# A change to a kernel

A Trainium2 kernel in raw Bass. Each change is traced through the code before it is run; then its result is given, and at the end why.

## The inputs

From the reference program:

~~~python
D_MODEL = 1024
BATCH = 1
SEQ = 512
DEPTH = 1
D_MIX = D_MODEL
DA_HEADS = 4
DA_HEAD_DIM = 64
DA_VAL_DIM = 2 * DA_HEAD_DIM
DA_QK = DA_HEADS * 2 * DA_HEAD_DIM
DA_WIDTH = DA_HEADS * DA_VAL_DIM
ML_HEADS = 4
ML_HEAD_DIM = (D_MIX - DA_WIDTH) // ML_HEADS
ML_WIDTH = ML_HEADS * ML_HEAD_DIM
ML_CONV = 4
ML_CHUNK = 64
IN_SPLITS = (DA_QK, DA_QK, DA_WIDTH, ML_WIDTH, ML_WIDTH, ML_WIDTH, ML_WIDTH, ML_HEADS, ML_HEADS)
N_IN = sum(IN_SPLITS)
MEM_LEN = 256
X_HEADS = 4
X_HEAD_DIM = D_MODEL // X_HEADS
N_GROUPS = 4
EXPERTS_PER_GROUP = 8
N_EXPERTS = N_GROUPS * EXPERTS_PER_GROUP
TOP_K = 2
D_EXPERT = 512
MOE_BLOCK = 128
Q_BLOCK = 128
ROPE_THETA = 10000.0
EPS = 1e-6
DEPTH_2 = 2
N_A = DEPTH_2 // 2
N_B = DEPTH_2 - N_A
CONV_CH = D_MODEL
CONV_W = 3
HEAD_DIM = 64
N_HEADS = D_MODEL // HEAD_DIM
N_KV_HEADS = 4
GROUP = N_HEADS // N_KV_HEADS
WINDOW = 128
BLOCK = 128
ROT_DIM = HEAD_DIM // 4
ROPE_THETA_2 = 500000.0
NEG_INF = -1e30
_drawn_inputs = setup_inputs
def setup_inputs(seed=0):
    out = dict(first_inputs(seed))
    for name, value in second_inputs(seed + 1).items():
        if name != "x":
            out[name + "_2"] = value
    return out
def setup_inputs(seed=0):
    import zlib
    import numpy as np
    out = dict(_drawn_inputs(seed))
    spreads = {}
    factors = {'ml_conv_b': 2.809,
     'ml_norm_g': 2.915,
     'norm_x_g': 4.585,
     'norm_mem_g': 5.724,
     'b_router_group': 3.744,
     'b_router_expert': 4.88,
     'ln_a_2': 2.677,
     'ln_kv_2': 8.0,
     'k_norm_2': 8.0,
     'ln_b_2': 8.0,
     'q_norm_2': 8.0,
     'sinks_2': 64.0}
    for name, (base, spread) in spreads.items():
        noise = np.random.default_rng([zlib.crc32(name.encode()), seed]).standard_normal(out[name].shape)
        drawn = base * np.exp(spread * noise) if base else spread * noise
        out[name] = jnp.asarray(drawn.astype(out[name].dtype))
    for name, factor in factors.items():
        out[name] = (out[name] * factor).astype(out[name].dtype)
    return out
~~~

## The kernel

This version passes the check below. Parts that the changes do not touch are left out, as marked.

~~~python
import math
from contextlib import ExitStack
import numpy as np
import concourse.bass as bass
from concourse import mybir
F32 = mybir.dt.float32
F32R = mybir.dt.float32r
BF16 = mybir.dt.bfloat16
I32 = mybir.dt.int32
U32 = mybir.dt.uint32
ALU = mybir.AluOpType
ACT = mybir.ActivationFunctionType
# ... lines 13 to 20 left out
HEADS = 4
# ... lines 22 to 42 left out
CONST_COLS = [("ident", P), ("mask_qk", P), ("mask_kq", P), ("rot", P), ("before", P), ("ones", P),
# ... lines 44 to 51 left out
def shape_constants():
# ... lines 53 to 57 left out
    put("ident", np.eye(P))
# ... lines 59 to 87 left out
def first_plan():
# ... lines 89 to 106 left out
    for h in range(HEADS + 1):
        if h < HEADS:
            plan.append((("m_row", h), "act"))
            plan += [(("ms", h, kb), "dve") for kb in range(NT)]
# ... lines 111 to 209 left out
        self.after = after
# ... lines 211 to 225 left out
        after = (by[last], emptied[last]) if last else None
# ... lines 227 to 234 left out
def build(nc, a, out):
# ... lines 236 to 240 left out
    with ctx:
# ... lines 242 to 266 left out
        small = sb("small", 1504)
# ... lines 268 to 276 left out
        ident = const("ident")
# ... lines 278 to 291 left out
        ss, ms, root, rstd = col(80), col(80), col(80), col(80)
# ... lines 293 to 563 left out
        def _(pool):
# ... lines 565 to 606 left out
            pool.wait_ge(bank_filled, U["ms", HEADS - 1, NT - 1].filled)
# ... lines 608 to 687 left out
        def _(pe):
# ... lines 689 to 696 left out
            def spin(o, n):
                for _ in range(n):
                    pe.matmul(o[:, 0:2 * P], ident, cst[:, 0:2 * P], start=True, stop=True)
# ... lines 700 to 744 left out
            def turn(us, name, src, ready):
                for k in range(KD):
                    o = fill(us, name, k)
                    for t in range(NT):
                        if k == 0:
                            pe.wait_ge(ready, t + 1)
                        last = pe.transpose(o[:, P * t:P * t + P], src[:, t, k:D:KD], ident)
# ... lines 752 to 777 left out
            for i in range(16 + 3):
# ... lines 779 to 794 left out
                if 2 <= i < 18:
# ... lines 796 to 798 left out
                    for kb in range(j % NT + 1):
                        last = pe.transpose(o[:, P * kb:P * kb + P], e_buf[:, j % 2, 0, P * kb:P * kb + P], ident)
# ... lines 801 to 810 left out
            for v, src in enumerate((g_bb, g_ex)):
                for t in range(NT):
                    last = pe.transpose(o[:, 16 * v + 4 * t:16 * v + 4 * t + 4], src[:, P * t:P * t + P],
                                        ident[0:HEADS, 0:HEADS])
# ... lines 815 to 819 left out
            def turn_y(m):
                o = fill(U, "y_t", m)
                pe.wait_ge(sem("y_rows_ready"), m + 1)
                for t in range(NT):
                    src = o_rows[:, t, m, :] if m < 4 else hm_rows[:, t, m - 4, :]
                    last = pe.transpose(o[:, P * t:P * t + P], src, ident)
                last.then_inc(bank_filled, 1)
            for h in range(HEADS + 1):
                if h < HEADS:
                    pe.matmul(fill(U, "m_row", h)[:, :], pick[:, P * h:P * h + P], g_M, start=True, stop=True)\
                      .then_inc(bank_filled, 1)
                    for kb in range(NT):
                        o = fill(U, "ms", h, kb)
# ... lines 833 to 837 left out
                if h >= 1:
                    for qb in range(NT):
                        o = fill(U, "mh", h - 1, qb)
                        wait_emptied(pe, U["ms", h - 1, qb])
# ... lines 842 to 863 left out
            wait_split(pe, chunk_no["wo1"], 0)
# ... lines 865 to 871 left out
            for k in range(KD // 2):
                o = fill(U, "mem_t", k)
                pe.wait_ge(sem("memn_ready"), MT)
                for kk in range(2):
                    for t in range(MT):
                        last = pe.transpose(o[:, MEM * kk + P * t:MEM * kk + P * t + P],
                                            mem_rows[:, t, 2 * k + kk:D:KD], ident)
                last.then_inc(bank_filled, 1)
            wait_split(pe, chunk_no["wo1"], 1)
# ... lines 881 to 892 left out
            for i in range(16 + 4):
# ... lines 894 to 898 left out
                if 2 <= i < 18:
# ... lines 900 to 902 left out
                    for kt in range(MT):
                        last = pe.transpose(o[:, P * kt:P * kt + P], xe[:, j % 4, P * kt:P * kt + P], ident)
# ... lines 905 to 914 left out
            def turn_x2(t):
                pe.wait_ge(sem("x2n_ready"), t + 1)
                for b in range(2):
                    o = fill(U, "x2_t", t, b)
                    for k in range(4):
                        last = pe.transpose(o[:, P * k:P * k + P], xn2[:, t, 4 * b + k:D:KD], ident)
# ... lines 921 to 956 left out
            def turn_rows(q, b):
                for k in range(4):
                    last = pe.transpose(bank[b][:, P * k:P * k + P], xg[q][:, k:512:4], ident)
# ... lines 960 to 971 left out
            def turn_gated(b):
                for k in range(4):
                    last = pe.transpose(bank[4 + b][:, SLOTS * k:SLOTS * k + SLOTS], gg[b][0:SLOTS, k:512:4],
                                        ident[0:SLOTS, 0:SLOTS])
# ... lines 976 to 1038 left out
            def turn_x4(t):
                for b in range(2):
# ... lines 1041 to 1045 left out
                    for k in range(4):
                        last = pe.transpose(o[:, P * k:P * k + P], y_back[t][:, 0, 4 * b + k:D:KD], ident)
# ... lines 1048 to 1072 left out
            def turn_tile(t):
                pe.wait_ge(sem("x5n_ready"), t + 1)
                for b in range(2):
                    o = fill(V, "x5_t", t, b)
                    for k in range(4):
                        last = pe.transpose(o[:, P * k:P * k + P], xn5[:, t % 2, 4 * b + k:D:KD], ident)
# ... lines 1079 to 1113 left out
            for g in range(WKV):
                o = fill(V, "k_t", g)
                for t in range(NT):
                    last = pe.transpose(o[:, P * t:P * t + P], k_dup[:, t, P * g:P * g + P], ident)
                last.then_inc(bank_filled, 1)
            pe.wait_ge(sem("q2_ready"), 1)
            for p in range(8):
                o = fill(V, "q_t", p)
                for t in range(NT):
                    last = pe.transpose(o[:, P * t:P * t + P], q_rows[:, t, P * p:P * p + P], ident)
# ... lines 1124 to 1133 left out
            for i in range(16 + 4):
# ... lines 1135 to 1149 left out
                if 3 <= i < 19:
# ... lines 1151 to 1153 left out
                    for kt in window_tiles(j):
                        o = fill(V, "wp", j, kt)
                        for q in range(4):
                            c0 = P * (kt - (nb == 0))
                            last = pe.transpose(o[:, P * q:P * q + P], wS[:, j % 4, q, c0:c0 + P], ident)
# ... lines 1159 to 1178 left out
        def _(act):
# ... lines 1180 to 1194 left out
            def roots(c0, c1):
                rooted[0] += 1
                act.wait_ge(sem("ms_ready"), rooted[0])
                act.activation(root[:, c0:c1], ms[:, c0:c1], ACT.Sqrt).then_inc(sem("root_ready"), 1)
            def high_parts(*names):
                for name in names:
                    for h in range(2):
                        high_half(name, h)
            def high_half(name, h):
                g = 2 * chunk_no[name] + h
                act.wait_ge(w_loaded[g % 4], 16 * (g // 4 + 1))
                if g >= 4:
                    wait_half_read(act, g - 4)
                hi, raw = quarter(g, True), quarter(g, False)
                if name in chunk_gain:
                    gain = chunk_gain[name]
                    for k in range(4):
                        last = act.activation(r32(hi[:, k, :]), raw[:, k, :], ACT.Copy,
                                              scale=gain[:, 4 * h + k:4 * h + k + 1])
                else:
                    last = act.activation(r32(hi), raw, ACT.Copy)
                last.then_inc(w_high_ready, 1)
# ... lines 1217 to 1222 left out
            act.activation(root[:, 79:80], ms[:, 79:80], ACT.Sqrt)
            for t in range(NT):
                act.wait_ge(sem(f"x_loaded{t}"), 16)
                sums(x_rows, t, t, xn[:, t, :])
                roots(t, t + 1)
            act.wait_ge(sem("consts_loaded"), 32)
            for k in range(KD):
                o = filled(U["x_t", k])
                act.activation(r32(hT[:, k, :]), o[:, :], ACT.Copy, scale=g_mix[:, k:k + 1])\
                   .then_inc(sem("high_ready"), 1)
                act.wait_ge(w_loaded[k // 4], 16)
                lo, hi = (quarter(k // 4, high)[:, k % 4, :] for high in (False, True))
                act.activation(r32(hi), lo, ACT.Copy).then_inc(sem("dq_high_ready"), 1)
            high_parts("dk")
            for j in range(HEADS):
                o = filled(U["qk", j])
                act.activation(qkT[:, j, :], o[:, :], ACT.Copy).then_inc(done, 1)
            act.wait_ge(sem("gate_abs_ready"), 1)
            act.activation(g_ex, g_l, ACT.Exp).then_inc(act_step, 1)
            act.wait_ge(act_step, 1)
            act.activation(g_l, g_ex, ACT.Ln, bias=1.0).then_inc(sem("gate_log_ready"), 1)
            act.wait_ge(sem("lam_sum_ready"), 1)
            act.activation(lam_s[:, 2:4], lam_s[:, 0:2], ACT.Exp).then_inc(sem("lam_exp_ready"), 1)
            high_parts("dv")
            for j in range(HEADS, 2 * HEADS):
                o = filled(U["qk", j])
                act.activation(qkT[:, j, :], o[:, :], ACT.Copy).then_inc(done, 1)
            high_parts("mq")
            for t in range(NT):
                o = filled(U["dv", t])
                act.activation(dv_rows[:, t, :], o[:, :], ACT.Copy).then_inc(done, 1)
            act.wait_ge(sem("qk_rotated"), 2 * HEADS)
            for i in range(16 + 3):
                if i < 16 and i % 4 == 0:
                    high_parts(("mk", "mv", "mo", "wo0")[i // 4])
                if i < 16:
                    h, qb = divmod(i, NT)
                    n = P * (qb + 1)
                    act.wait_ge(sem("da_max_ready"), i + 1)
                    if i >= 2:
                        act.wait_ge(bank_filled, U["da_t", i - 2].filled)
                    for m in range(2):
                        c = 2 * (i % 2) + m
                        o = filled(U["ds", i, m])
                        act.activation(e_buf[:, i % 2, m, 0:n], o[:, 0:n], ACT.Exp, bias=neg[:, c:c + 1],
                                       scale=DA_DIM ** -0.5, accum_out=zsum[:, c:c + 1]).then_inc(done, 1)
                    if i < 8:
                        o = filled(U["proj", i])
                        act.activation(mqkT[:, i, :], o[:, :], ACT.Copy).then_inc(done, 1)
                    elif i >= 12:
                        o = filled(U["proj", i])
                        act.activation(moT[:, i - 12, :], o[:, :], ACT.Copy).then_inc(done, 1)
                if i >= 3:
                    j = i - 3
                    h, qb = divmod(j, NT)
                    o = filled(U["do", j])
                    act.activation(o_rows[:, qb, h, :], o[:, 0:P], ACT.Copy).then_inc(act_step, 1)
                    act.wait_ge(act_step, 2 + j)
                    act.activation(o[:, 0:P], o[:, 0:P], ACT.Square, accum_out=ss[:, 32 + j:33 + j]).then_inc(done, 1)
                if i == 13:
                    act.wait_ge(sem("conv_done"), 8)
                    for m in range(8):
                        act.activation(mqkT[:, m, :], mqkT[:, m, :], ACT.Silu).then_inc(sem("silu_ready"), 1)
            def high_y(m):
                o = filled(U["y_t", m])
                act.activation(r32(yT[:, m, :]), o[:, :], ACT.Copy, scale=g_sub_s).then_inc(sem("high_ready"), 1)
            wait_emptied(act, U["gates_t",])
            act.activation(em, mT, ACT.Exp, scale=-1.0).then_inc(sem("em_ready"), 1)
            for h in range(HEADS):
                o = filled(U["m_row", h])
                act.wait_ge(sem("diag_ready"), h + 1)
                for kb in range(NT):
                    n = NT * h + kb
                    if n >= 2:
                        wait_emptied(act, U[("ms",) + divmod(n - 2, NT)])
                    bias = bT[:, 4 * kb + h:4 * kb + h + 1]
                    if kb < NT - 1:
                        rest = act.activation(d_buf[:, n % 2, P:SEQ - P * kb], o[:, P * kb + P:SEQ], ACT.Exp, bias=bias)
                        if kb == NT - 2:
                            rest.then_inc(done, 1)
                    act.activation(d_buf[:, n % 2, 0:P], arg_diag[:, h % 2, P * kb:P * kb + P], ACT.Exp,
# ... lines 1304 to 1318 stand in the diff
            roots(48, 64)
            act.wait_ge(sem("mem_loaded"), 16)
            for t in range(MT):
                sums(mem_rows, t, NT + t)
            for m in range(4, 8):
                wait_emptied(act, U["y_t", m])
                act.activation(r32(yT[:, m, :]), lowT[:, m, :], ACT.Copy).then_inc(sem("high_ready"), 1)
            roots(NT, NT + MT)
            high_parts("xk0")
            act.wait_ge(sem("more_loaded"), 16 * 8)
            for k in range(KD // 2):
                o = filled(U["mem_t", k])
                for kk in range(2):
                    last = act.activation(r32(memT[:, 2 * k + kk, :]), o[:, MEM * kk:MEM * kk + MEM], ACT.Copy,
                                          scale=g_mem[:, 2 * k + kk:2 * k + kk + 1])
                last.then_inc(sem("high_ready"), 1)
            for t in range(NT):
                wait_emptied(act, U["wo", 1, t])
                sums(x_rows, t, 8 + t)
            roots(8, 8 + NT)
            high_parts("xk1")
            for m in range(8):
                if m == 4:
                    high_parts("xv0")
                o = filled(U["xk", m])
                act.activation(xkT[:, m, :], o[:, 0:MEM], ACT.Copy).then_inc(done, 1)
            high_cols(U, "x1_t", g_x)
            high_parts("xv1")
            for n in range(2):
                if n == 1:
                    high_parts("xq0")
                for t in range(MT):
                    o = filled(U["xv", n, t])
                    act.activation(xv_rows[:, t, 512 * n:512 * n + 512], o[:, :], ACT.Copy).then_inc(done, 1)
            high_parts("xq1")
            for m in range(8):
                if m == 4:
                    high_parts("xw0")
                    act.activation(root[:, 79:80], ms[:, 79:80], ACT.Exp)
                o = filled(U["xq", m])
                act.activation(xqT[:, m, :], o[:, :], ACT.Copy, scale=1.0 / 16).then_inc(done, 1)
            for i in range(16 + 4):
                if i in (4, 8):
                    high_half("xw1", i // 8)
                if i < 16:
                    o = filled(U["xs", i])
                    act.wait_ge(sem("xmax_ready"), i + 1)
                    if i >= 4:
                        act.wait_ge(bank_filled, U["xp", i - 4].filled)
                    c = i % 8
                    act.activation(xe[:, i % 4, :], o[:, 0:MEM], ACT.Exp, bias=neg[:, c:c + 1],
                                   accum_out=zsum[:, c:c + 1]).then_inc(done, 1)
                if cross_out(i):
                    h, d = cross_out(i)
                    o = filled(U["xo", h, d])
                    act.activation(r32(yT[:, 2 * h + d, :]), o[:, :], ACT.Copy).then_inc(sem("high_ready"), 1)
            for t in range(NT + 1):
                if t < NT:
                    wait_emptied(act, U["xw", 1, t])
                    sums(x_rows, t, 12 + t, spare2[:, t % 2, :])
                if t >= 1:
                    o = filled(U["x2_t", t - 1, 0])
                    act.activation(hT[:, 0:4, P * t - P:P * t], o[:, :].rearrange("p (k q) -> p k q", k=4), ACT.Copy)\
                       .then_inc(done, 1)
                if t < NT:
                    roots(12 + t, 13 + t)
            act.wait_ge(sem("dif_ready"), 1)
            act.activation(pexp[:, :, 0:GROUPS + 1], dif[:, :, 0:GROUPS + 1], ACT.Exp).then_inc(sem("pexp_ready"), 1)
            h_done, g_turned = sem("h_done"), sem("g_turned")
            def silu(b):
                return act.activation(sil[b][SLOTS:P, :], bank[2 + b][0:SLOTS, :], ACT.Silu)
            def gated_cols(b):
                return act.activation(gT[b], bank[4 + b][:, 0:4 * SLOTS].rearrange("p (k s) -> p k s", k=4), ACT.Copy)
            def pair(i, first=False):
                for b in range(2):
                    e = 2 * i + b
                    act.wait_ge(h_done, e + 1)
                    if not first:
                        act.wait_ge(sem("g_ready"), e - 1)
                    silu(b).then_inc(sem("silu_e_ready"), 1)
# ... lines 1399 to 1416 left out
            act.activation(root[:, 79:80], ms[:, 79:80], ACT.Sqrt)
# ... lines 1418 to 1470 left out
            for t in range(NT):
# ... lines 1472 to 1474 left out
                if t >= 1:
                    high_tile(t - 1)
                    if t == 1 or t == 3:
                        high_half("kv", t // 2)
            high_half("q0", 0)
            high_tile(NT - 1)
            high_half("q0", 1)
# ... lines 1482 to 1501 left out
            high_half("wb0", 0)
# ... lines 1503 to 1505 left out
            high_half("wb0", 1)
# ... lines 1507 to 1521 left out
            for i in range(16 + 5):
                if i < 16:
# ... lines 1524 to 1527 left out
                    for hh in range(2):
                        o = filled(V["ws", i, hh])
                        for pr in range(2):
                            q = 2 * hh + pr
                            c = 8 * (i % 2) + q
                            last = act.activation(wS[:, i % 4, q, 0:n], o[:, n * pr:n * pr + n], ACT.Exp,
# ... lines 1534 to 1536 left out
                    act.activation(stat[:, 16 + c:20 + c], stat[:, c:c + 4], ACT.Exp).then_inc(sem("w_exp_ready"), 1)
# ... lines 1538 to 1547 left out
        def _(dve):
# ... lines 1549 to 1555 left out
            def rstds(n_sums, spans):
# ... lines 1557 to 1560 left out
                for c0, c1, width in spans:
                    last = dve.tensor_scalar(ms[:, c0:c1], ss[:, c0:c1], 1.0 / width, EPS, ALU.mult, ALU.add)
                last.then_inc(sem("ms_ready"), 1)
                dve.wait_ge(sem("root_ready"), ms_total[0])
                own(dve.reciprocal(rstd[:, spans[0][0]:spans[-1][1]], root[:, spans[0][0]:spans[-1][1]]))
# ... lines 1566 to 1579 left out
            dve.memset(ms[:, 79:80], 1.0).then_inc(sem("one_ready"), 1)
# ... lines 1581 to 1587 left out
            for s in range(2):
                own(dve.tensor_scalar(r32(w_gates_split[s]), ident[:, 0:GATE_M].unsqueeze(1).to_broadcast([P, KD, GATE_M]),
# ... lines 1590 to 1614 left out
            own(dve.tensor_tensor_scan(g_a_sum, g_f, g_min, 0.0, ALU.add, ALU.add))
            own(dve.tensor_tensor(g_bb, g_i, g_a_sum, ALU.subtract))
            own(dve.tensor_tensor_scan(g_M, g_min, g_bb, 0.0, ALU.add, ALU.max))
            dve.tensor_tensor(g_ex, g_M, g_a_sum, ALU.add).then_inc(sem("gates_ready"), 1)
            dve.wait_ge(sem("lam_exp_ready"), 1)
            own(dve.tensor_tensor(neg_lam, lam_s[:, 3:4], lam_s[:, 2:3], ALU.subtract))
            own(dve.tensor_scalar(neg_lam, neg_lam, -LAM_INIT, None, ALU.add))
            for j in range(2 * HEADS):
                o = filled(U["qk_rot", j])
                dve.tensor_tensor(rope_tmp, o[:, :], sinT, ALU.mult).then_inc(done, 1)
                own(dve.tensor_tensor(qkT[:, j, :], qkT[:, j, :], cosT, ALU.mult))
                dve.tensor_tensor(qkT[:, j, :], qkT[:, j, :], rope_tmp, ALU.add).then_inc(sem("qk_rotated"), 1)
                dve.wait_ge(sem("qk_rotated"), j + 1)
            def conv(j):
                wait_emptied(dve, U["proj", j])
                w = lambda tap: conv_w[:, KD * tap + j:KD * tap + j + 1]
                acc = conv_tmp[:, j % 2, :]
                own(dve.tensor_scalar(acc, convT[:, j, 0:SEQ], w(0), conv_b[:, j:j + 1], ALU.mult, ALU.add))
                for tap in range(1, CONV1 - 1):
                    own(dve.scalar_tensor_tensor(acc, convT[:, j, tap:tap + SEQ], w(tap), acc, ALU.mult, ALU.add))
                dve.scalar_tensor_tensor(mqkT[:, j, :], mqkT[:, j, :], w(CONV1 - 1), acc, ALU.mult, ALU.add)\
                   .then_inc(sem("conv_done"), 1)
            dve.wait_ge(sem("pads_zero"), 2)
            for i in range(16 + 2):
                if i < 16:
                    h, qb = divmod(i, NT)
                    n = P * (qb + 1)
                    c = 2 * (i % 2)
                    for m in range(2):
                        o = filled(U["ds", i, m])
                        last = dve.tensor_tensor(o[:, n - P:n], o[:, n - P:n], const("mask_qk"), ALU.add)
                    own(last)
                    for m in range(2):
                        last = dve.tensor_reduce(mx[:, c + m:c + m + 1], bank[U["ds", i, m].bank][:, 0:n], AX.X, ALU.max)
                    own(last)
                    dve.tensor_scalar(neg[:, c:c + 2], mx[:, c:c + 2], -(DA_DIM ** -0.5), None, ALU.mult)\
                       .then_inc(sem("da_max_ready"), 1)
                if 1 <= i <= 16:
                    j = i - 1
                    h, qb = divmod(j, NT)
                    n, c = P * (qb + 1), 2 * (j % 2)
                    wait_emptied(dve, U["ds", j, 1])
                    own(dve.reciprocal(rz[:, c:c + 2], zsum[:, c:c + 2]))
                    own(dve.tensor_tensor(rz[:, c + 1:c + 2], rz[:, c + 1:c + 2], neg_lam, ALU.mult))
                    e0, e1 = e_buf[:, j % 2, 0, 0:n], e_buf[:, j % 2, 1, 0:n]
                    own(dve.tensor_scalar(e0, e0, rz[:, c:c + 1], None, ALU.mult))
                    dve.scalar_tensor_tensor(e0, e1, rz[:, c + 1:c + 2], e0, ALU.mult, ALU.add)\
                       .then_inc(sem("da_ready"), 1)
                    if i in CONV_AT:
                        conv(CONV_AT[i])
                if 8 <= i < 12:
                    o = filled(U["proj", i])
                    dve.tensor_copy(mv_rows[:, i - 8, :, 0:P], o[:, :].rearrange("p (h d) -> p h d", h=HEADS))\
                       .then_inc(done, 1)
                if i >= 2:
                    j = i - 2
                    h, qb = divmod(j, NT)
                    n = P * (qb + 1)
                    o = filled(U["da_t", j])
                    if j >= 2:
                        dve.wait_ge(bank_filled, U["do", j - 2].filled)
                    dve.tensor_copy(daT[:, j % 2, 0:qb + 1, :], o[:, 0:n].rearrange("p (k q) -> p k q", q=P))\
                       .then_inc(done, 1)
            o = filled(U["gates_t",])
            dve.tensor_copy(bmT, o[:, 0:32]).then_inc(done, 1)
            wait_emptied(dve, U["do", 15])
            ms_total[0] += 1
            dve.tensor_scalar(ms[:, 32:48], ss[:, 32:48], 1.0 / P, EPS, ALU.mult, ALU.add).then_inc(sem("ms_ready"), 1)
            def normalise_o(m):
                if m == 0:
                    dve.wait_ge(sem("root_ready"), ms_total[0])
                    own(dve.reciprocal(rstd[:, 32:48], root[:, 32:48]))
                v = o_rows[:, :, m, :]
                r = rstd[:, 32 + 4 * m:36 + 4 * m].unsqueeze(2).to_broadcast([P, NT, P])
                dve.tensor_tensor(v, v, r, ALU.mult).then_inc(sem("y_rows_ready"), 1)
            def low_y(m):
                o = filled(U["y_t", m])
                wait_high()
                dve.scalar_tensor_tensor(r32(lowT[:, m, :]), o[:, :], g_sub_s, r32_read(yT[:, m, :]), ALU.mult,
                                         ALU.subtract).then_inc(done, 1)
# ... lines 1695 to 1706 stand in the diff
                    n = SEQ - P * kb
                    dve.scalar_tensor_tensor(sdT[:, h % 2, kb, P * kb:SEQ], o[:, P * kb:SEQ], float(P) ** -0.5,
                                             d_buf[:, (NT * h + kb) % 2, 0:n], ALU.mult, ALU.mult).then_inc(done, 1)
            def head_rows(h):
                for qb in range(NT):
                    o = filled(U["mh", h, qb])
                    last = dve.tensor_copy(den[:, qb:qb + 1], o[:, P:P + 1])
                own(last)
                own(dve.scalar_tensor_tensor(size, den, -1.0, den, ALU.mult, ALU.max))
                own(dve.tensor_tensor(size, size, em[:, h:4 * NT:4], ALU.max))
                own(dve.reciprocal(recip, size))
# ... lines 1718 to 1723 stand in the diff
                own(last)
                for qb in range(NT):
# ... lines 1726 to 1742 stand in the diff
                if h == 2:
                    low_y(0)
                    low_y(1)
            own(dve.tensor_scalar(ss[:, 48:64], mv[:, 1:32:2], float(P), None, ALU.mult))
            rstds(0, [(48, 64, P)])
            for h in range(HEADS):
                for t in range(NT):
                    c = NT * h + t
                    last = dve.tensor_scalar(hm_rows[:, t, h, :], hm_rows[:, t, h, :], mv[:, 2 * c:2 * c + 1],
                                             rstd[:, 48 + c:49 + c], ALU.subtract, ALU.mult)
                last.then_inc(sem("y_rows_ready"), 1)
            for m in range(4, 8):
                o = filled(U["y_t", m])
                dve.wait_ge(sem("sig_ready"), m - 3)
                dve.scalar_tensor_tensor(lowT[:, m, :], o[:, :], g_ml[:, m - 4:m - 3], moT[:, m - 4, :],
                                         ALU.mult, ALU.mult).then_inc(done, 1)
            for m in range(4, 8):
                wait_high()
                dve.tensor_tensor(r32(lowT[:, m, :]), lowT[:, m, :], r32_read(yT[:, m, :]), ALU.subtract)\
                   .then_inc(sem("y_low_ready"), 1)
            rstds(MT, [(NT, NT + MT, D)])
            for t in range(MT):
                dve.tensor_scalar(mem_rows[:, t, :], mem_rows[:, t, :], rstd[:, NT + t:NT + t + 1], None, ALU.mult)\
                   .then_inc(sem("memn_ready"), 1)
            def add_row(name, n, t):
                o = filled(U[name, n, t])
                v = x_rows[:, t, 512 * n:512 * n + 512]
                dve.tensor_tensor(v, o[:, :], v, ALU.add).then_inc(done, 1)
            dve.wait_ge(sem("x_again"), 16 * NT)
            for t in range(NT):
                add_row("wo", 0, t)
            dve.wait_ge(sem("more_loaded"), 16 * 8)
            for k in range(KD // 2):
                o = filled(U["mem_t", k])
                wait_high()
                for kk in range(2):
                    j = 2 * k + kk
                    last = dve.scalar_tensor_tensor(r32(mem_lo[:, j, :]), o[:, MEM * kk:MEM * kk + MEM], g_mem[:, j:j + 1],
                                                    r32_read(memT[:, j, :]), ALU.mult, ALU.subtract)
                last.then_inc(done, 1)
            for t in range(NT):
                add_row("wo", 1, t)
            rstds(NT, [(8, 8 + NT, D)])
            normalise(8, sem("x1n_ready"))
            low_cols(U, "x1_t", g_x)
            for i in range(16 + 5):
                if i < 16:
                    o = filled(U["xs", i])
                    c = i % 8
                    dve.tensor_reduce(neg[:, c:c + 1], o[:, 0:MEM], AX.X, ALU.max, negate=True)\
                       .then_inc(sem("xmax_ready"), 1)
                if 1 <= i <= 16:
                    j = i - 1
                    c = j % 8
                    wait_emptied(dve, U["xs", j])
                    own(dve.reciprocal(rz[:, c:c + 1], zsum[:, c:c + 1]))
                    dve.tensor_scalar(xe[:, j % 4, :], xe[:, j % 4, :], rz[:, c:c + 1], None, ALU.mult)\
                       .then_inc(sem("xp_ready"), 1)
                if cross_out(i - 1):
                    h, d = cross_out(i - 1)
                    o = filled(U["xo", h, d])
                    wait_high()
                    dve.tensor_tensor(r32(lowT[:, 2 * h + d, :]), o[:, :], r32_read(yT[:, 2 * h + d, :]),
                                      ALU.subtract).then_inc(done, 1)
                if 2 <= i < 18:
                    j = i - 2
                    h, t = divmod(j, NT)
                    o = filled(U["xp", j])
                    if h >= 2 and t == 0:
                        dve.wait_ge(bank_filled, U["xo", h - 2, 1].filled)
                    dve.tensor_copy(pT[:, h % 2, :, P * t:P * t + P], o[:, 0:MEM].rearrange("p (k q) -> p k q", q=P))\
                       .then_inc(done, 1)
            for t in range(NT):
                add_row("xw", 0, t)
            dve.wait_ge(sem("router_loaded"), 32)
            dve.tensor_tensor(router_w, router_w, g_ffn.unsqueeze(2).to_broadcast([P, KD, GROUPS + EXPERTS]), ALU.mult)\
               .then_inc(sem("router_scaled"), 1)
            for t in range(NT + 2):
                if t < NT:
                    add_row("xw", 1, t)
# ... lines 1823 to 1990 left out
            def normalise_x4(t):
                c = 16 + 2 * t
                dve.wait_ge(sem("ss_ready"), summed + (3, 4, 6, 8)[t])
                own(dve.tensor_scalar(ms[:, c:c + 1], ss[:, 16 + t:17 + t], 1.0 / D, EPS, ALU.mult, ALU.add))
                own(dve.tensor_scalar(ms[:, c + 1:c + 2], ss[:, 20 + t:21 + t], 1.0 / D, None, ALU.mult))
                dve.scalar_tensor_tensor(ms[:, c + 1:c + 2], ms[:, c:c + 1], EPS, ms[:, c + 1:c + 2], ALU.mult, ALU.add)\
# ... lines 1997 to 1999 left out
                own(dve.reciprocal(rstd[:, c:c + 2], root[:, c:c + 2]))
# ... lines 2001 to 2069 left out
            own(dve.tensor_copy(ident16, ident))
# ... lines 2071 to 2201 left out
~~~

## The check

Each version is built for the chip and then run in the instruction-level simulator with its race detector on. The run must end, and the outputs must be finite and agree with the reference within bounds. A version can fail by a data race, a semaphore race, a deadlock, NaN or inf, wrong values, a read of memory that it has not written, or a refusal by the build. The simulator fills memory that was never written with NaN and refuses most reads of bytes that still belong to an earlier tile.

## Change 1, to the kernel above

~~~diff
--- before.py
+++ after.py
@@ -1304,15 +1304,16 @@
                                    bias=bias).then_inc(sem("d_ready"), 1)
                 if h == 0:
                     roots(32, 48)
+                    act.activation(root[:, 78:79], ms[:, 78:79], ACT.Exp)
                 elif h == 1:
                     high_half("wo1", 0)
                 elif h == 2:
                     high_y(0)
                     high_y(1)
-                    high_half("wo1", 1)
                 else:
                     high_y(2)
                     high_y(3)
+                    high_half("wo1", 1)
             wait_emptied(act, U["proj", 15])
             for m in range(HEADS):
                 act.activation(moT[:, m, :], moT[:, m, :], ACT.Sigmoid).then_inc(sem("sig_ready"), 1)
@@ -1695,12 +1696,13 @@
             dve.wait_ge(sem("em_ready"), 1)
             mv, bn = stat[:, 0:32], stat[:, 32:56]
             den, size, recip = (stat[:, 56 + NT * n:56 + NT * (n + 1)] for n in range(3))
-            def weighted_scores(h):
+            def diagonal(h):
                 o = filled(U["m_row", h])
                 dve.tensor_tensor(arg_diag[:, h % 2, :].rearrange("p (k q) -> p k q", k=NT),
                                   o[:, :].rearrange("p (k q) -> p k q", k=NT),
                                   const("mask_kq").unsqueeze(1).to_broadcast([P, NT, P]), ALU.add)\
                    .then_inc(sem("diag_ready"), 1)
+            def weighted_scores(h):
                 for kb in range(NT):
                     o = filled(U["ms", h, kb])
                     dve.wait_ge(sem("d_ready"), NT * h + kb + 1)
@@ -1718,6 +1720,7 @@
                 for qb in range(NT):
                     dve.tensor_scalar(hm_rows[:, qb, h, :], bank[U["mh", h, qb].bank][:, 0:P], recip[:, qb:qb + 1], None,
                                       ALU.mult).then_inc(done, 1)
+            def head_stats(h):
                 for qb in range(NT):
                     wait_emptied(dve, U["mh", h, qb])
                     last = dve.bn_stats(bn[:, 6 * qb:6 * qb + 6], hm_rows[:, qb, h, :])
@@ -1726,17 +1729,22 @@
                     c = NT * h + qb
                     last = dve.bn_aggr(mv[:, 2 * c:2 * c + 2], bn[:, 6 * qb:6 * qb + 6])
                 own(last)
+            diagonal(0)
             for h in range(HEADS + 1):
                 if h < HEADS:
                     weighted_scores(h)
-                if h == 0:
-                    normalise_o(0)
-                    normalise_o(1)
                 if h == 3:
                     low_y(2)
                     low_y(3)
                 if h >= 1:
                     head_rows(h - 1)
+                if h + 1 < HEADS:
+                    diagonal(h + 1)
+                if h == 0:
+                    normalise_o(0)
+                    normalise_o(1)
+                if h >= 1:
+                    head_stats(h - 1)
                 if h == 1:
                     normalise_o(2)
                     normalise_o(3)
~~~

### Trace

1. Hunks in order.
 - Act, h==0: adds `act.activation(root[:, 78:79], ms[:, 78:79], ACT.Exp)` after `roots(32, 48)`; touches column 78 of `ms` and `root`, no semaphore.
 - Act: `high_half("wo1", 1)` moves from the end of h==2 to the end of h==3; touches `w_high_ready`, `w_loaded`.
 - DVE: the `arg_diag` write becomes `diagonal(h)`, incrementing `diag_ready`.
 - DVE: the `bn_stats`/`bn_aggr` part becomes `head_stats(h)`.
 - DVE loop: `diagonal(0)` first; `diagonal(h + 1)` after `head_rows(h - 1)`; `normalise_o(0)`, `normalise_o(1)` and the statistics come after that.

2. New Exp: who writes `ms[:, 78]` before it? `ss, ms, root, rstd = col(80), ...` are slices of `small`. Writes to `ms` before h==0 that are printed: `dve.memset(ms[:, 79:80], 1.0)`, covering column 79 alone; `rstds`, whose spans follow the sums (x tiles in 0 to 3); and `ms[:, 32:48]` just before. The `roots(32, 48)` wait on `ms_ready` covers the write of those columns. Later writes include 48:64, 4:6, 8:12, 12 to 15, and 16 to 23 in `normalise_x4`. None of these is column 78. `act.activation(root[:, c0:c1], ms[:, c0:c1], ACT.Sqrt)` writes `root`, not `ms`.

3. Could the neighbour's convention cover it? The other table-warming lines all read `ms[:, 79:80]`: the first Sqrt, the Exp in the xq loop and the later Sqrt. That column has its own memset and `one_ready`. A slice `78:79` does not include column 79. Lines 1566 to 1579 and parts of the pool block are left out, so a wider memset there cannot be excluded. The printed lines give column 78 no writer, and a memset for 79 alone argues against a wider one. The read meets NaN fill in memory never written.

4. Is the new instruction otherwise legal? It is a [128,1] SBUF input and output on ScalarE, scale and bias default. The Trainium skill's "ScalarE: Activation LUTs" gives a cost for each switch of table set, which explains the Exp warming after Sqrt. It raises no `done`, so the counts for PSUM release stay.

5. Moved `high_half("wo1", 1)`: does the order of `w_high_ready` change? Before: wo1 half 0 (h==1), half 1 (h==2), then xk0 after the loop. After: half 0 (h==1), half 1 (h==3), xk0. Same order. PE's `wait_split(pe, chunk_no["wo1"], 1)` comes after the `mem_t` transposes, past the loop; `high_y(2)` waits `y_t` 2, whose PE fill waits `y_rows_ready`. No printed path makes it need half 1. Pool's interleaving is left out.

6. `diagonal` reordered: is `arg_diag` overwritten early? Buffer is `h % 2`. `diagonal(1)` writes slot 1, first use. `diagonal(2)` writes slot 0 after `weighted_scores(1)`. Act's slot 0 reads for head 0 end with `d_ready` 4, and `weighted_scores(0)` waited for `NT * 0 + 3 + 1` = 4. `diagonal(3)` writes slot 1 after `weighted_scores(1)` waited for 8. The semaphore waits close this.

7. Is `m_row` released before DVE has read it? Act's `done` for `m_row` follows `act.wait_ge(sem("diag_ready"), h + 1)`. Diagonals still go 0,1,2,3, so value h+1 means head h. Closed.

8. Deadlock: `diagonal(1)` waits for `m_row` 1 before `normalise_o(0)` raises `y_rows_ready`. PE order is m_row 0, ms(0,*), anything at lines 842 to 863, then m_row 1. If `turn_y(0)` stood in iteration 0, a cycle would arise; those lines are left out. DVE takes `low_y(0)` only at h==2, after `head_rows(1)`, which does not point to iteration 0. At h==1, `diagonal(2)` follows `head_rows(0)`, whose `mh` units PE fills before m_row 2. At h==3 no `diagonal` is called, and at h==4 none either. No cycle is shown.

9. DVE `done` order: before, ws(h), low_y(2),(3) at h==3, head_rows, low_y(0),(1) at h==2. After, the same; neither `diagonal` nor `head_stats` raises it. `head_stats(h)` keeps `wait_emptied(dve, U["mh", h, qb])` before reading `hm_rows`, and runs before the next `head_rows`, so `recip` is not rewritten before its readers have completed. `own(last)` stays on both groups. Closed.

10. Weighing: the DVE reordering and the weight move keep their buffers and counts, with one possible cycle behind unprinted lines. The Exp at h==0 reads `ms[:, 78:79]`, which no printed line writes, on every schedule. It should be met first, as a read of memory never written; its NaN result goes only to `root` column 78, so the read itself is the fault rather than wrong output. The remaining doubt is an unprinted wider memset.

Verdict before the run: it reads memory that it has not written, or goes out of bounds (chance of passing: 14 in 100).

### Result

The version read memory that it had not written, or went out of bounds.

~~~text
RuntimeError: Attempt to read data for sbuf tensor small (id: 32) accessed memory that's uninitialized
~~~

## Trying a fix

Steps 2 and 3 found this fault: the tensor `small` of the message holds `ms`, and the added Exp reads `ms[:, 78:79]`, which no printed line writes. The repair must give it a written source; column 79 has `dve.memset(ms[:, 79:80], 1.0)` and serves the other warming lines.

~~~diff
--- before.py
+++ after.py
@@ -1305,5 +1305,5 @@
                 if h == 0:
                     roots(32, 48)
-                    act.activation(root[:, 78:79], ms[:, 78:79], ACT.Exp)
+                    act.activation(root[:, 79:80], ms[:, 79:80], ACT.Exp)
                 elif h == 1:
                     high_half("wo1", 0)
~~~

Column 79 is set once by the memset before this read, and the first Sqrt warming already reads it on the same engine, so the read is of written bytes. Writing `root[:, 79:80]` repeats what the xq loop does, and no printed line reads that column. No count changes. What remains is a fault hidden behind the first: `diagonal(1)` waiting ahead of `normalise_o(0)`, or the moved `high_half("wo1", 1)` against unprinted PE and pool lines. Chance of passing: 82 in 100.

The patched version passed the check.

The run confirms that a written source ends the refusal; it proves no hunk alone, and the patched version was not run on a chip. The patch cures the fault and gives up nothing: the early Exp stays. Widening `dve.memset(ms[:, 79:80], 1.0)` to column 78 would likely serve too. That `small` holds `ms`, and that column 79 is set "once", rest partly on left-out lines.

## Why change 1 failed

The deciding rule is the checker's: memory that an instruction such as this activation reads must be written before it is read, even where nothing uses the result. Before the change no printed line read the unwritten column. On a chip (not run) the old line would compute Exp of leftover bytes into a column that no printed line reads, so by the code only the checker objects.

The trace in hindsight. The forecast before the run of change 1 was right. Steps 2 and 3 decided it, and both hold for the read at h==0. Step 3 left open a wider memset in the omitted lines; the message, with the one-line repair, settles that none covered column 78 before the read. Step 8 left open a cycle through `turn_y(0)` behind omitted lines, and step 5 left open Pool's interleaving; the patched version keeps both reorderings and ends its run, so neither deadlocks in the simulator. The buffer and count arguments of steps 6, 7 and 9 recount correctly from the printed lines.

To carry over. When a change adds a dummy activation to load a table early, check that the exact column it reads has a writer ordered before it; a memset of the neighbouring scratch column does not cover it.
